# Full macaron block (two SwiGLU halves, dilated attention plus retention, adaLN) as hand-synchronised four-engine streams with a split-float32r weight ring

A Trainium2 kernel in raw Bass, reviewed for correctness before it was run.

## The reference

~~~python
import math
import jax, jax.numpy as jnp
from jax import lax
import numpy as np
D_MODEL = 2048
BATCH = 1
SEQ = 256
DEPTH = 1
MIX_WIDTH = D_MODEL
ATT_HEADS = 8
ATT_HEAD_DIM = (MIX_WIDTH // 2) // ATT_HEADS
ATT_WIDTH = ATT_HEADS * ATT_HEAD_DIM
DILATED_CONFIGS = ((128, 1), (512, 4), (2048, 16))
RET_HEADS = 8
RET_V_DIM = (MIX_WIDTH - ATT_WIDTH) // RET_HEADS
RET_K_DIM = RET_V_DIM // 2
RET_QK_WIDTH = RET_HEADS * RET_K_DIM
RET_WIDTH = RET_HEADS * RET_V_DIM
RET_CHUNK = 128
IN_WIDTHS = (ATT_WIDTH, ATT_WIDTH, ATT_WIDTH, RET_QK_WIDTH, RET_QK_WIDTH, RET_WIDTH, RET_WIDTH)
IN_WIDTH = sum(IN_WIDTHS)
IN_SPLITS = tuple(int(i) for i in np.cumsum(IN_WIDTHS)[:-1])
D_FF = ((8 * D_MODEL // 3 + 255) // 256) * 256
N_ADA = 9
EPS = 1e-6
kernel_name = 'hybrid_dilated_attn_retention_macaron_adaln'
def _rmsnorm(x, g):
    xf = x.astype(jnp.float32)
    y = xf * lax.rsqrt(jnp.mean(xf * xf, axis=-1, keepdims=True) + EPS)
    return (y * g.astype(jnp.float32)).astype(x.dtype)
def _modulate(h, shift, scale):
    return h * (1.0 + scale) + shift
def _swiglu(h, w_gate, w_up, w_down):
    return (jax.nn.silu(h @ w_gate) * (h @ w_up)) @ w_down
def _dilated_branch(q, k, v, window, dilation):
    b, s, h, dh = q.shape
    blk = window // dilation
    span = blk * dilation
    s_pad = -(-s // span) * span
    nb = s_pad // span
    pad = ((0, 0), (0, s_pad - s), (0, 0), (0, 0))
    def split(t):
        return jnp.pad(t, pad).reshape(b, nb, blk, dilation, h, dh)
    def with_prev(t):
        prev = jnp.pad(t, ((0, 0), (1, 0), (0, 0), (0, 0), (0, 0), (0, 0)))[:, :-1]
        return jnp.concatenate([prev, t], axis=2)
    qb = split(q)
    kk = with_prev(split(k))
    vv = with_prev(split(v))
    scores = jnp.einsum('bnqrhd,bnkrhd->bnrhqk', qb, kk).astype(jnp.float32) * (dh ** -0.5)
    qi = jnp.arange(blk)[:, None]
    kj = jnp.arange(2 * blk)[None, :]
    dist = qi + blk - kj
    band = (dist >= 0) & (dist <= blk)
    valid = band[None] & ((jnp.arange(nb)[:, None, None] > 0) | (kj >= blk)[None])
    scores = jnp.where(valid[:, None, None], scores, -jnp.inf)
    m = jnp.max(scores, axis=-1, keepdims=True)
    p = jnp.exp(scores - m)
    den = jnp.sum(p, axis=-1)
    o = jnp.einsum('bnrhqk,bnkrhd->bnqrhd', p, vv.astype(jnp.float32))
    o = o / jnp.transpose(den, (0, 1, 4, 2, 3))[..., None]
    lse = jnp.transpose(m[..., 0] + jnp.log(den), (0, 1, 4, 2, 3))
    o = o.reshape(b, s_pad, h, dh)[:, :s]
    lse = lse.reshape(b, s_pad, h)[:, :s]
    return o, lse
def _dilated_attention(q, k, v):
    outs, lses = [], []
    for window, dilation in DILATED_CONFIGS:
        o, lse = _dilated_branch(q, k, v, window, dilation)
        outs.append(o)
        lses.append(lse)
    w = jax.nn.softmax(jnp.stack(lses, axis=0), axis=0)
    return jnp.sum(w[..., None] * jnp.stack(outs, axis=0), axis=0)
def _rotate_every_two(t):
    t1 = t[..., ::2]
    t2 = t[..., 1::2]
    return jnp.stack([-t2, t1], axis=-1).reshape(t.shape)
def _retention(q, k, v, g):
    b, s, h, dk = q.shape
    dv = v.shape[-1]
    pos = jnp.arange(s, dtype=jnp.float32)
    angle = jnp.repeat(1.0 / (10000.0 ** jnp.linspace(0.0, 1.0, dk // 2, dtype=jnp.float32)), 2)
    theta = pos[:, None] * angle[None, :]
    cos = jnp.cos(theta)[None, :, None, :]
    sin = jnp.sin(theta)[None, :, None, :]
    q = q.astype(jnp.float32)
    k = k.astype(jnp.float32) * (dk ** -0.5)
    v = v.astype(jnp.float32)
    q = q * cos + _rotate_every_two(q) * sin
    k = k * cos + _rotate_every_two(k) * sin
    log_g = jnp.log(1.0 - 2.0 ** (-5.0 - jnp.arange(h, dtype=jnp.float32)))
    C = RET_CHUNK
    n = s // C
    qc = q.reshape(b, n, C, h, dk)
    kc = k.reshape(b, n, C, h, dk)
    vc = v.reshape(b, n, C, h, dv)
    idx = jnp.arange(C, dtype=jnp.float32)
    diff = idx[:, None] - idx[None, :]
    decay = jnp.where(diff[None] >= 0, jnp.exp(jnp.maximum(diff, 0.0)[None] * log_g[:, None, None]), 0.0)
    intra = jnp.einsum('bnihd,bnjhd->bnhij', qc, kc) * decay[None, None]
    intra = jnp.einsum('bnhij,bnjhe->bnihe', intra, vc)
    zeta = jnp.exp((C - 1.0 - idx)[None, :] * log_g[:, None])
    kv = jnp.einsum('bnjhd,bnjhe,hj->nbhde', kc, vc, zeta)
    g_chunk = jnp.exp(C * log_g)[None, :, None, None]
    def step(state, kv_c):
        return g_chunk * state + kv_c, state
    _, r_prev = lax.scan(step, jnp.zeros((b, h, dk, dv), jnp.float32), kv)
    xi = jnp.exp((idx + 1.0)[:, None] * log_g[None, :])
    cross = jnp.einsum('bnihd,nbhde->bnihe', qc, r_prev) * xi[None, None, :, :, None]
    o = (intra + cross).reshape(b, s, h, dv)
    mu = jnp.mean(o, axis=-1, keepdims=True)
    var = jnp.mean(jnp.square(o - mu), axis=-1, keepdims=True)
    o = ((o - mu) * lax.rsqrt(var + EPS)).reshape(b, s, h * dv)
    return o * jax.nn.silu(g.astype(jnp.float32))
def _token_mix(h, w_in, w_out):
    b, s, _ = h.shape
    proj = h @ w_in
    aq, ak, av, rq, rk, rv, rg = jnp.split(proj, IN_SPLITS, axis=-1)
    att = _dilated_attention(aq.reshape(b, s, ATT_HEADS, ATT_HEAD_DIM),
                             ak.reshape(b, s, ATT_HEADS, ATT_HEAD_DIM),
                             av.reshape(b, s, ATT_HEADS, ATT_HEAD_DIM)).reshape(b, s, ATT_WIDTH)
    ret = _retention(rq.reshape(b, s, RET_HEADS, RET_K_DIM),
                     rk.reshape(b, s, RET_HEADS, RET_K_DIM),
                     rv.reshape(b, s, RET_HEADS, RET_V_DIM), rg)
    y = jnp.concatenate([att, ret], axis=-1).astype(h.dtype)
    return y @ w_out
def setup_inputs(seed: int = 0) -> dict:
    key = jax.random.key(seed)
    ks = jax.random.split(key, 16)
    D = D_MODEL
    f32 = jnp.float32
    def nrm(k, shape, scale):
        return jax.random.normal(k, shape, f32) * scale
    def gain(k):
        return 1.0 + 0.01 * jax.random.normal(k, (DEPTH, D), f32)
    return {
        'x': jax.random.normal(ks[0], (BATCH, SEQ, D), f32),
        'c': jax.random.normal(ks[1], (BATCH, D), f32),
        'w_ada': nrm(ks[2], (DEPTH, D, N_ADA * D), 0.5 * D ** -0.5),
        'b_ada': nrm(ks[3], (DEPTH, N_ADA * D), 0.01),
        'g_ffn1': gain(ks[4]),
        'w1_gate': nrm(ks[5], (DEPTH, D, D_FF), D ** -0.5),
        'w1_up': nrm(ks[6], (DEPTH, D, D_FF), D ** -0.5),
        'w1_down': nrm(ks[7], (DEPTH, D_FF, D), D_FF ** -0.5),
        'g_mix': gain(ks[8]),
        'w_in': nrm(ks[9], (DEPTH, D, IN_WIDTH), D ** -0.5),
        'w_out': nrm(ks[10], (DEPTH, MIX_WIDTH, D), MIX_WIDTH ** -0.5),
        'g_ffn2': gain(ks[11]),
        'w2_gate': nrm(ks[12], (DEPTH, D, D_FF), D ** -0.5),
        'w2_up': nrm(ks[13], (DEPTH, D, D_FF), D ** -0.5),
        'w2_down': nrm(ks[14], (DEPTH, D_FF, D), D_FF ** -0.5),
        'g_final': 1.0 + 0.01 * jax.random.normal(ks[15], (D,), f32),
    }
def reference(x, c, w_ada, b_ada, g_ffn1, w1_gate, w1_up, w1_down, g_mix, w_in, w_out,
              g_ffn2, w2_gate, w2_up, w2_down, g_final):
    b = x.shape[0]
    for l in range(DEPTH):
        ada = (jax.nn.silu(c) @ w_ada[l] + b_ada[l]).reshape(b, N_ADA, 1, D_MODEL)
        sh1, sc1, gt1, sh2, sc2, gt2, sh3, sc3, gt3 = [ada[:, i] for i in range(N_ADA)]
        h = _modulate(_rmsnorm(x, g_ffn1[l]), sh1, sc1)
        x = x + 0.5 * gt1 * _swiglu(h, w1_gate[l], w1_up[l], w1_down[l])
        h = _modulate(_rmsnorm(x, g_mix[l]), sh2, sc2)
        x = x + gt2 * _token_mix(h, w_in[l], w_out[l])
        h = _modulate(_rmsnorm(x, g_ffn2[l]), sh3, sc3)
        x = x + 0.5 * gt3 * _swiglu(h, w2_gate[l], w2_up[l], w2_down[l])
    return _rmsnorm(x, g_final)
_drawn_inputs = setup_inputs
def setup_inputs(seed=0):
    import zlib
    import numpy as np
    out = dict(_drawn_inputs(seed))
    spreads = {}
    factors = {'b_ada': 5.944, 'g_ffn1': 8.0, 'g_mix': 8.0, 'g_ffn2': 8.0, 'g_final': 5.49}
    for name, (base, spread) in spreads.items():
        noise = np.random.default_rng([zlib.crc32(name.encode()), seed]).standard_normal(out[name].shape)
        drawn = base * np.exp(spread * noise) if base else spread * noise
        out[name] = __import__('jax').numpy.asarray(drawn.astype(out[name].dtype))
    for name, factor in factors.items():
        out[name] = (out[name] * factor).astype(out[name].dtype)
    return out
~~~

## The kernel

A first version; none has passed the check yet.

The kernel keeps the residual transposed in SBUF and streams all weights through a four-slot ring. ScalarE rounds each chunk to float32r and VectorE forms the remainder, so three fast matmuls give near-fp32 products. The adaLN projection runs as VectorE multiply-adds spread between weight chunks and is reduced by a ones matmul. The three dilated branches become one softmax weighted by a count table, and retention becomes one decay-weighted 256x256 product. Credit semaphores and per-phase offsets order everything without barriers.

~~~python
from contextlib import ExitStack
import numpy as np
import concourse.bass as bass
import concourse.mybir as mybir
F32 = mybir.dt.float32
F32R = mybir.dt.float32r
ALU = mybir.AluOpType
ACT = mybir.ActivationFunctionType
AX = mybir.AxisListType
P = 128
T = 256
D = 2048
DT = D // P
FF = 5632
GW = 512
NT = GW // P
KC = 2
CH = KC * GW
RING = 4
SETS = 2
HEADS = 8
DH = 128
DK = 64
MIX_IN = 6144
EPS = 1e-6
ATT_SCALE = DH ** -0.5
RET_SCALE = DK ** -0.5
NEG = -1.0e30
FA = 6
FB = FF // GW - FA
ADA_CHUNKS = DT // KC
ADA_STEPS = DT
ACC = 8
AQ, AK, AV, RQ, RK, RV, RG = 0, 8, 16, 24, 28, 32, 40
NORM_PARTS = 4
class Phase:
    def __init__(self, kind, bodies, kt, ada, reduce, norm=None):
        self.kind, self.bodies, self.ada, self.reduce, self.norm = kind, bodies, ada, reduce, norm
        self.group_chunks = kt // KC
        self.chunks = 2 * self.group_chunks
UP, DOWN, IN, OUT = "up", "down", "in", "out"
PHASES = [
    Phase(UP, FA, DT, 1, True, norm=0), Phase(DOWN, 2, FA * NT, 1, False),
    Phase(UP, FB, DT, 1, True), Phase(DOWN, 2, FB * NT, 2, True),
    Phase(IN, MIX_IN // GW // 2, DT, 1, True, norm=1), Phase(OUT, 2, DT, 2, True),
    Phase(UP, FA, DT, 0, False, norm=2), Phase(DOWN, 2, FA * NT, 0, False),
    Phase(UP, FB, DT, 0, False), Phase(DOWN, 2, FB * NT, 0, False),
]
MIX = 4
ADA_FIRST = 2 * D // GW
ADA_MIX = 1
def plan():
    rows, c, g, a, h, r = [], 0, 0, ADA_FIRST, 0, 0
    for i, p in enumerate(PHASES):
        rows.append((c, g, a, h, r))
        c += p.chunks * p.bodies
        g += 2 * p.bodies
        a += p.ada * p.bodies + (ADA_MIX if i == MIX else 0)
        h += p.bodies if p.kind == UP else 0
        r += 2 * p.bodies if p.kind in (DOWN, OUT) else 0
    rows.append((c, g, a, h, r))
    return [list(x) for x in zip(*rows)]
CHUNK0, GROUP0, ADA0, HID0, RES0 = plan()
NORM_AT = [i for i, p in enumerate(PHASES) if p.norm is not None] + [len(PHASES)]
REDUCED = [ADA_FIRST]
for _i, _p in enumerate(PHASES):
    REDUCED.append(ADA0[_i + 1] if _p.reduce else REDUCED[-1])
assert ADA0[-1] == 9 * D // GW and all(p.chunks % RING == 0 for p in PHASES)
assert all(ADA0[i + 1] - REDUCED[i] <= ACC for i in range(len(PHASES)))
def reductions(i):
    return 1 + sum(p.reduce for p in PHASES[:i + 1])
TABLE = [("ident", P), ("ones_mean", P), ("ones_col", 2), ("rotate", P), ("cos", T), ("sin", T),
         ("mask", 3 * P), ("count", 3 * P), ("decay", HEADS * T)]
def tables():
    i = np.arange(P)
    part = {"ident": np.eye(P), "ones_mean": np.full((P, P), 1.0 / D), "ones_col": np.ones((P, 2))}
    rotate = np.zeros((P, P))
    rotate[i[1::2], i[0::2]] = -1.0
    rotate[i[0::2], i[1::2]] = 1.0
    part["rotate"] = rotate
    angle = np.repeat(np.float32(1.0) / (np.float32(10000.0) ** np.linspace(0, 1, DK // 2, dtype=np.float32)), 2)
    theta = (angle[i % DK][:, None] * np.arange(T, dtype=np.float32)[None, :]).astype(np.float64)
    part["cos"], part["sin"] = np.cos(theta), np.sin(theta)
    dist = np.concatenate([i[:, None] - i[None, :], i[:, None] + P - i[None, :], i[:, None] - i[None, :]], 1)
    count = sum(((dist >= 0) & (dist <= window) & (dist % dilation == 0)).astype(float)
                for window, dilation in ((128, 1), (512, 4), (2048, 16)))
    part["mask"], part["count"] = np.where(count > 0, 0.0, NEG), count
    far = np.arange(T)[None, :] - i[:, None]
    log_g = np.log(1.0 - 2.0 ** (-5.0 - np.arange(HEADS)))
    part["decay"] = np.concatenate(
        [np.where(far >= 0, np.exp(np.maximum(far, 0) * lg) * RET_SCALE, 0.0) for lg in log_g], 1)
    return np.concatenate([part[n] for n, _ in TABLE], 1).astype(np.float32)
def build(nc, x_in_t, c_in_t, w_ada, b_ada_t, gains_t, w_all, table_t, out_t):
    with ExitStack() as ctx:
        def sb(name, shape, dt=F32):
            return ctx.enter_context(nc.sbuf_tensor(name, shape, dt))
        def sem(name):
            return ctx.enter_context(nc.semaphore(name))
        xs = sb("residual", [P, DT, T])
        xsp = sb("x_split", [P, DT, 2 * T], F32R)
        raw = sb("w_raw", [P, RING, CH])
        whi = sb("w_hi", [P, RING, CH], F32R)
        wlo = sb("w_lo", [P, RING, CH], F32R)
        araw = sb("ada_raw", [P, RING, CH])
        acc = sb("ada_acc", [P, ACC, GW])
        s0 = sb("scratch0", [P, NT, T])
        s1 = sb("scratch1", [P, NT, T])
        s2 = sb("scratch2", [P, NT, T])
        s3 = sb("scratch3", [P, NT, T])
        tab = sb("table", [P, table_t.shape[1]])
        ada = sb("ada", [P, 9 * DT])
        gain = sb("gains", [P, 4, DT])
        scl = sb("mod_scale", [P, DT])
        gate = sb("res_gate", [P, DT])
        cc = sb("cond", [P, 2, DT])
        credit = sb("credit", [P, 5])
        rms = s1[:, 2, :]
        var = s1[:, 3, 0:6 * HEADS].rearrange("p (a n) -> p a n", a=3)
        mv = s1[:, 3, 64:64 + 4 * HEADS].rearrange("p (n a) -> p n a", a=2)
        stats = s1[:, 3, 128:140].rearrange("p (n a) -> p n a", n=2)
        mx = sb("score_max", [P, 2, 2])
        nmx = sb("neg_max", [P, 2, 2])
        den = sb("den", [P, 2, 2])
        rden = sb("rden", [P, 2, 2])
        HID_BYTES = FA * NT * 2 * T * 4
        assert HID_BYTES == (MIX_IN // P) * T * 4
        top = (nc.sbuf_usable_end - HID_BYTES) // 32 * 32
        assert nc.sbuf_base <= top, (nc.sbuf_base, top)
        hid = nc.alloc_sbuf_tensor_at("hidden", [P, FA * NT, 2 * T], F32R, offset=top)
        proj = nc.alloc_sbuf_tensor_at("projections", [P, MIX_IN // P, T], F32, offset=top)
        ps = ctx.enter_context(nc.psum_tensor("banks", [P, 8, 512], F32))
        tb, at = {}, 0
        for name, n in TABLE:
            tb[name] = tab[:, at:at + n]
            at += n
        ident, ones_mean, ones_col, rotate = tb["ident"], tb["ones_mean"], tb["ones_col"], tb["rotate"]
        cos, sin, mask, count = tb["cos"], tb["sin"], tb["mask"], tb["count"]
        const_in = sem("const_in")
        x_loaded = sem("x_loaded")
        raw_in = [sem(f"raw_in{i}") for i in range(RING)]
        ada_in = [sem(f"ada_in{i}") for i in range(RING)]
        hi_ready = sem("hi_ready")
        lo_ready = sem("lo_ready")
        w_free = sem("w_free")
        ada_step = sem("ada_step")
        in_kept = sem("in_kept")
        silu_ready = sem("silu_ready")
        hid_f32 = sem("hid_f32")
        hid_hi = sem("hid_hi")
        hid_ready = sem("hid_ready")
        res_step = sem("res_step")
        c_ready = sem("c_ready")
        ada_sum = sem("ada_sum")
        ada_out = sem("ada_out")
        sq_ready = sem("sq_ready")
        part_ready = sem("part_ready")
        mean_ready = sem("mean_ready")
        inv_ready = sem("inv_ready")
        rms_ready = sem("rms_ready")
        scl_ready = sem("scl_ready")
        xn_ready = sem("xn_ready")
        mod_f32 = sem("mod_f32")
        mod_hi = sem("mod_hi")
        mod_ready = sem("mod_ready")
        dve_step = sem("dve_step")
        act_step = sem("act_step")
        v_turned = sem("v_turned")
        v_kept = sem("v_kept")
        g_silu = sem("g_silu")
        rot_done = sem("rot_done")
        rot_kept = sem("rot_kept")
        ra_done = sem("ra_done")
        ra_kept = sem("ra_kept")
        ro_done = sem("ro_done")
        ro_kept = sem("ro_kept")
        var_ready = sem("var_ready")
        std_ready = sem("std_ready")
        ro_norm = sem("ro_norm")
        rt_done = sem("rt_done")
        y_f32 = sem("y_f32")
        y_hi = sem("y_hi")
        y_ready = sem("y_ready")
        sc_done = sem("sc_done")
        sc_masked = sem("sc_masked")
        max_ready = sem("max_ready")
        exp_ready = sem("exp_ready")
        p_ready = sem("p_ready")
        pt_done = sem("pt_done")
        pt_kept = sem("pt_kept")
        ao_done = sem("ao_done")
        out_ready = sem("out_ready")
        out_stored = sem("out_stored")
        block = ctx.enter_context(nc.Block())
        def ahead_range(i, peeled):
            return range(PHASES[i].chunks - (RING if peeled else 0))
        def ahead(i, it, j):
            p = PHASES[i]
            return (it * p.chunks + (CHUNK0[i] + RING + j),
                    it * (p.chunks // RING) + (CHUNK0[i] + RING + j) // RING)
        def group_end(i, it, g):
            p = PHASES[i]
            return it * p.chunks + (RING + CHUNK0[i] + (g + 1) * p.group_chunks)
        def spread(total, j, n):
            return range(total * j // n, total * (j + 1) // n)
        def att_buf(s, h):
            flat = s[:, :, :].rearrange("p a t -> p (a t)")
            return flat[:, (h % 2) * 512:(h % 2) * 512 + 3 * P]
        def run_phases(eng, body, after):
            for i, p in enumerate(PHASES):
                last = i == len(PHASES) - 1
                with eng.Fori(0, p.bodies - 1 if last else p.bodies) as it:
                    body(i, p, it, False)
                if last:
                    body(i, p, p.bodies - 1, True)
                after(i, p)
        @block.sync
        def _(sp):
            def ada_chunk(group, k):
                sp.wait_ge(ada_step, group * ADA_STEPS + 2 * (k + 1))
                sp.dma_start(araw[:, k % RING, :], w_ada[bass.ds(group * ADA_CHUNKS + k, 1), :, :]
                             .rearrange("a p n -> (a p) n")).then_inc(ada_in[k % RING], 16)
            def w_chunk(number, slot):
                sp.wait_ge(lo_ready, number + 1)
                sp.dma_start(raw[:, slot, :], w_all[bass.ds(number, 1), :, :]
                             .rearrange("a p n -> (a p) n")).then_inc(raw_in[slot], 16)
            sp.dma_start(xs[:, :, :], x_in_t).then_inc(x_loaded, 16)
            sp.dma_start(cc[:, 0, :], c_in_t).then_inc(const_in, 16)
            sp.dma_start(ada[:, :], b_ada_t).then_inc(const_in, 16)
            sp.dma_start(gain[:, :, :], gains_t).then_inc(const_in, 16)
            sp.dma_start(tab[:, :], table_t).then_inc(const_in, 16)
            with sp.Fori(0, ADA_FIRST) as g:
                for k in range(ADA_CHUNKS):
                    ada_chunk(g, k)
            for q in range(RING):
                w_chunk(q, q)
            def body(i, p, it, peeled):
                for j in ahead_range(i, peeled):
                    w_chunk(ahead(i, it, j)[0], j % RING)
                    for s in spread(p.ada * ADA_CHUNKS, j, p.chunks):
                        ada_chunk(it * p.ada + (ADA0[i] + s // ADA_CHUNKS), s % ADA_CHUNKS)
            def after(i, p):
                if i == MIX:
                    for k in range(ADA_CHUNKS):
                        ada_chunk(ADA0[i + 1] - ADA_MIX, k)
            run_phases(sp, body, after)
            for q in range(4):
                sp.wait_ge(out_ready, q + 1)
                sp.dma_start(out_t[:, 4 * q:4 * q + 4, :], xs[:, 4 * q:4 * q + 4, :]).then_inc(out_stored, 16)
            sp.wait_ge(out_stored, 64)
        @block.scalar
        def _(act):
            def w_hi(number, uses, slot):
                act.wait_ge(raw_in[slot], uses * 16 + 16)
                act.wait_ge(w_free, number + 1)
                nc.scalar.copy(whi[:, slot, :], raw[:, slot, :]).then_inc(hi_ready, 1)
            def squares(n):
                if n == 0:
                    act.wait_ge(x_loaded, 16)
                else:
                    act.wait_ge(res_step, SETS + RES0[NORM_AT[n]])
                for q in range(NORM_PARTS):
                    nc.scalar.activation(proj[:, 4 * q:4 * q + 4, :], xs[:, 4 * q:4 * q + 4, :],
                                         ACT.Square).then_inc(sq_ready, 1)
            def root(n):
                act.wait_ge(inv_ready, n + 1)
                nc.scalar.activation(rms, s1[:, 1, :], ACT.Sqrt).then_inc(rms_ready, 1)
            def modulate(n):
                act.wait_ge(scl_ready, n + 1)
                for j in range(DT // 2):
                    act.wait_ge(xn_ready, 8 * n + j + 1)
                    if j >= 2:
                        act.wait_ge(mod_ready, 8 * n + j - 1)
                    h = 2 * (j % 2)
                    for t in range(2):
                        k = 2 * j + t
                        ins = nc.scalar.activation(s3[:, h + t, :], s2[:, h + t, :], ACT.Identity,
                                                   bias=ada[:, 3 * n * DT + k:3 * n * DT + k + 1],
                                                   scale=scl[:, k:k + 1])
                    ins.then_inc(mod_f32, 1)
                    act.wait_ge(mod_f32, 8 * n + j + 1)
                    nc.scalar.copy(xsp[:, 2 * j:2 * j + 2, 0:T], s3[:, h:h + 2, :]).then_inc(mod_hi, 1)
            def heads():
                def keep_v(m):
                    act.wait_ge(v_turned, m + 1)
                    nc.scalar.copy(proj[:, (RV + m) if m < 8 else (AV + m - 8), :],
                                   ps[:, m % 2, 0:T]).then_inc(v_kept, 1)
                for m in range(8):
                    keep_v(m)
                act.wait_ge(in_kept, SETS + 2 * PHASES[MIX].bodies)
                nc.scalar.activation(proj[:, RG:RG + 8, :], proj[:, RG:RG + 8, :], ACT.Silu).then_inc(g_silu, 1)
                for m in range(8, 16):
                    keep_v(m)
                for h in range(HEADS):
                    act.wait_ge(ro_done, h + 1)
                    nc.scalar.copy(proj[:, RV + h, :], ps[:, 6 + h % 2, 0:T]).then_inc(ro_kept, 1)
                act.wait_ge(var_ready, 1)
                nc.scalar.activation(var[:, 2, :], var[:, 1, :], ACT.Sqrt).then_inc(std_ready, 1)
                for h in range(HEADS):
                    act.wait_ge(y_f32, h + 1)
                    nc.scalar.copy(xsp[:, HEADS + h, 0:T], s3[:, h % 2, :]).then_inc(y_hi, 1)
                for s in range(HEADS + 2):
                    if s < HEADS:
                        act.wait_ge(max_ready, s + 1)
                        e = att_buf(s0, s)
                        nc.scalar.activation(e[:, 0:P], e[:, 0:P], ACT.Exp, bias=nmx[:, s % 2, 0:1])
                        nc.scalar.activation(e[:, P:3 * P], e[:, P:3 * P], ACT.Exp,
                                             bias=nmx[:, s % 2, 1:2]).then_inc(exp_ready, 1)
                    if 1 <= s <= HEADS:
                        h = s - 1
                        act.wait_ge(pt_done, h + 1)
                        if h >= 2:
                            act.wait_ge(ao_done, h - 1)
                        nc.scalar.copy(att_buf(s1, h), ps[:, 4 + h % 2, 0:3 * P]).then_inc(pt_kept, 1)
                    if s >= 2:
                        h = s - 2
                        act.wait_ge(ao_done, h + 1)
                        nc.scalar.copy(xsp[:, h, 0:T], ps[:, 6 + h % 2, 0:T]).then_inc(y_hi, 1)
            act.wait_ge(const_in, 64)
            nc.scalar.activation(cc[:, 1, :], cc[:, 0, :], ACT.Silu).then_inc(c_ready, 1)
            squares(0)
            root(0)
            for q in range(RING):
                w_hi(q, 0, q)
            modulate(0)
            def body(i, p, it, peeled):
                for j in ahead_range(i, peeled):
                    if p.kind == UP and j == p.group_chunks:
                        act.wait_ge(w_free, group_end(i, it, 0))
                        nc.scalar.activation(s1[:, :, :], ps[:, 0:NT, 0:T], ACT.Silu).then_inc(silu_ready, 1)
                    number, uses = ahead(i, it, j)
                    w_hi(number, uses, j % RING)
                if p.kind == UP:
                    act.wait_ge(hid_f32, it + (HID0[i] + 1))
                    nc.scalar.copy(hid[:, bass.ds(it * NT, NT), 0:T], s3[:, :, :]).then_inc(hid_hi, 1)
            def after(i, p):
                if i == MIX:
                    heads()
                if i + 1 < len(PHASES) and PHASES[i + 1].norm is not None:
                    n = PHASES[i + 1].norm
                    squares(n)
                    root(n)
                    modulate(n)
            run_phases(act, body, after)
            squares(3)
            root(3)
        @block.vector
        def _(dve):
            steps = [0]
            def then(ins):
                steps[0] += 1
                ins.then_inc(dve_step, 1)
                dve.wait_ge(dve_step, steps[0])
            def w_lo(number, slot):
                dve.wait_ge(hi_ready, number + 1)
                nc.vector.tensor_tensor(wlo[:, slot, :], raw[:, slot, :], whi[:, slot, :].bitcast(F32),
                                        ALU.subtract).then_inc(lo_ready, 1)
            def ada_mac(group, k, slot):
                chunk = k // KC
                src = araw[:, chunk % RING, (k % KC) * GW:(k % KC) * GW + GW]
                dst = acc[:, bass.ds(slot, 1), :].rearrange("p a n -> p (a n)")
                if k % KC == 0:
                    dve.wait_ge(ada_in[chunk % RING],
                                group * (16 * ADA_CHUNKS // RING) + (chunk // RING + 1) * 16)
                if k == 0:
                    nc.vector.tensor_scalar(dst, src, cc[:, 1, 0:1], None, ALU.mult).then_inc(ada_step, 1)
                else:
                    dve.wait_ge(ada_step, group * ADA_STEPS + (2 * RING + k))
                    nc.vector.scalar_tensor_tensor(out=dst, in0=src, scalar=cc[:, 1, k:k + 1], in1=dst,
                                                   op0=ALU.mult, op1=ALU.add).then_inc(ada_step, 1)
            def ada_keep(rnd, first, n):
                dve.wait_ge(ada_sum, rnd)
                c = slice(first * NT, (first + n) * NT)
                nc.vector.tensor_tensor(ada[:, c], ps[:, 1, 0:n * NT], ada[:, c], ALU.add).then_inc(ada_out, 1)
                dve.wait_ge(ada_out, rnd)
            def set_gate(layer, factor):
                c = slice((3 * layer + 2) * DT, (3 * layer + 3) * DT)
                then(nc.vector.tensor_scalar(gate[:, :], ada[:, c], factor, None, ALU.mult))
            def mean_squares(n):
                for q in range(NORM_PARTS):
                    dve.wait_ge(sq_ready, NORM_PARTS * n + q + 1)
                    nc.vector.tensor_reduce(s0[:, q, :], proj[:, 4 * q:4 * q + 4, :].rearrange("p a t -> p t a"),
                                            AX.X, ALU.add).then_inc(part_ready, 1)
                dve.wait_ge(mean_ready, n + 1)
                then(nc.vector.tensor_scalar(s1[:, 0, :], ps[:, 0, 0:T], EPS, None, ALU.add))
                nc.vector.reciprocal(s1[:, 1, :], s1[:, 0, :]).then_inc(inv_ready, 1)
            def modulate(n):
                c = slice((3 * n + 1) * DT, (3 * n + 2) * DT)
                nc.vector.scalar_tensor_tensor(out=scl[:, :], in0=ada[:, c], scalar=1.0, in1=gain[:, n, :],
                                               op0=ALU.add, op1=ALU.mult).then_inc(scl_ready, 1)
                dve.wait_ge(rms_ready, n + 1)
                def lo(j):
                    dve.wait_ge(mod_hi, 8 * n + j + 1)
                    h = 2 * (j % 2)
                    nc.vector.tensor_tensor(xsp[:, 2 * j:2 * j + 2, T:2 * T], s3[:, h:h + 2, :],
                                            xsp[:, 2 * j:2 * j + 2, 0:T].bitcast(F32),
                                            ALU.subtract).then_inc(mod_ready, 1)
                for j in range(DT // 2):
                    if j >= 2:
                        dve.wait_ge(mod_f32, 8 * n + j - 1)
                    h = 2 * (j % 2)
                    for t in range(2):
                        ins = nc.vector.tensor_tensor(s2[:, h + t, :], xs[:, 2 * j + t, :], rms, ALU.mult)
                    ins.then_inc(xn_ready, 1)
                    if j >= 1:
                        lo(j - 1)
                lo(DT // 2 - 1)
            def take_group(i, p, it, g):
                if p.kind == UP and g == 0:
                    return
                dve.wait_ge(w_free, group_end(i, it, g))
                r = ps[:, NT * g:NT * g + NT, 0:T]
                if p.kind == UP:
                    dve.wait_ge(silu_ready, it + (HID0[i] + 1))
                    nc.vector.tensor_tensor(s3[:, :, :], s1[:, :, :], r, ALU.mult).then_inc(hid_f32, 1)
                elif p.kind == IN:
                    nc.vector.tensor_copy(proj[:, bass.ds(it * 2 * NT + g * NT, NT), :], r).then_inc(in_kept, 1)
                else:
                    for n in range(NT):
                        tile = it * 2 * NT + (g * NT + n)
                        x = xs[:, bass.ds(tile, 1), :].rearrange("p a t -> p (a t)")
                        ins = nc.vector.scalar_tensor_tensor(out=x, in0=r[:, n, :], scalar=gate[:, bass.ds(tile, 1)],
                                                             in1=x, op0=ALU.mult, op1=ALU.add)
                    ins.then_inc(res_step, 1)
            def hid_lo(i, it):
                dve.wait_ge(hid_hi, it + (HID0[i] + 1))
                tiles = bass.ds(it * NT, NT)
                nc.vector.tensor_tensor(hid[:, tiles, T:2 * T], s3[:, :, :], hid[:, tiles, 0:T].bitcast(F32),
                                        ALU.subtract).then_inc(hid_ready, 1)
            def retention():
                for j in range(4):
                    dve.wait_ge(rot_done, j + 1)
                    if j >= 1:
                        dve.wait_ge(rot_kept, j)
                    for t in range(2):
                        x = proj[:, RQ + 2 * j + t, :]
                        nc.vector.tensor_tensor(s0[:, t, :], x, cos, ALU.mult)
                        ins = nc.vector.tensor_tensor(s1[:, t, :], ps[:, 2 + j % 2, t * T:t * T + T], sin, ALU.mult)
                    then(ins)
                    nc.vector.tensor_tensor(proj[:, RQ + 2 * j:RQ + 2 * j + 2, :], s0[:, 0:2, :], s1[:, 0:2, :],
                                            ALU.add).then_inc(rot_kept, 1)
                for s in range(HEADS + 1):
                    if s < HEADS:
                        dve.wait_ge(ra_done, s + 1)
                        if s >= 2:
                            dve.wait_ge(ro_done, s - 1)
                        a, bank = att_buf(s2, s), 4 + s % 2
                        dec = tb["decay"][:, s * T:s * T + T]
                        nc.vector.tensor_tensor(a[:, 0:T], ps[:, bank, 0:T], dec, ALU.mult)
                        nc.vector.tensor_tensor(a[:, T:T + P], ps[:, bank, T:T + P], dec[:, 0:P],
                                                ALU.mult).then_inc(ra_kept, 1)
                    if s >= 1:
                        h = s - 1
                        dve.wait_ge(ro_kept, h + 1)
                        nc.vector.bn_stats(stats[:, 0, :], proj[:, RV + h, 0:P])
                        then(nc.vector.bn_stats(stats[:, 1, :], proj[:, RV + h, P:T]))
                        nc.vector.bn_aggr(mv[:, 2 * h, :], stats[:, 0, :])
                        then(nc.vector.bn_aggr(mv[:, 2 * h + 1, :], stats[:, 1, :]))
                then(nc.vector.tensor_scalar(var[:, 0, :], mv[:, :, 1], EPS, None, ALU.add))
                nc.vector.reciprocal(var[:, 1, :], var[:, 0, :]).then_inc(var_ready, 1)
                dve.wait_ge(std_ready, 1)
                def norm(h):
                    for t in range(2):
                        o = proj[:, RV + h, t * P:t * P + P]
                        ins = nc.vector.tensor_scalar(o, o, mv[:, 2 * h + t, 0:1], var[:, 2, 2 * h + t:2 * h + t + 1],
                                                      ALU.subtract, ALU.mult)
                    ins.then_inc(ro_norm, 1)
                norm(0)
                dve.wait_ge(g_silu, 1)
                for s in range(HEADS + 1):
                    if s + 1 < HEADS:
                        norm(s + 1)
                    if s < HEADS:
                        dve.wait_ge(rt_done, s + 1)
                        if s >= 2:
                            dve.wait_ge(y_ready, s - 1)
                        nc.vector.tensor_tensor(s3[:, s % 2, :], ps[:, 2 + s % 2, 0:T], proj[:, RG + s, :],
                                                ALU.mult).then_inc(y_f32, 1)
                    if s >= 1:
                        h = s - 1
                        dve.wait_ge(y_hi, h + 1)
                        nc.vector.tensor_tensor(xsp[:, HEADS + h, T:2 * T], s3[:, h % 2, :],
                                                xsp[:, HEADS + h, 0:T].bitcast(F32), ALU.subtract).then_inc(y_ready, 1)
            def attention():
                for s in range(HEADS + 3):
                    if s < HEADS:
                        dve.wait_ge(sc_done, s + 1)
                        if s >= 2:
                            dve.wait_ge(pt_done, s - 1)
                        e = att_buf(s0, s)
                        nc.vector.scalar_tensor_tensor(out=e, in0=ps[:, s % 2, 0:3 * P], scalar=ATT_SCALE, in1=mask,
                                                       op0=ALU.mult, op1=ALU.add).then_inc(sc_masked, 1)
                        dve.wait_ge(sc_masked, s + 1)
                        nc.vector.tensor_reduce(mx[:, s % 2, 0:1], e[:, 0:P], AX.X, ALU.max)
                        then(nc.vector.tensor_reduce(mx[:, s % 2, 1:2], e[:, P:3 * P], AX.X, ALU.max))
                        nc.vector.tensor_scalar(nmx[:, s % 2, :], mx[:, s % 2, :], -1.0, None,
                                                ALU.mult).then_inc(max_ready, 1)
                        for k in range(2 * s, 2 * s + 2):
                            ada_mac(ADA0[MIX + 1] - ADA_MIX, k, ADA0[MIX + 1] - ADA_MIX - REDUCED[MIX])
                    if 1 <= s <= HEADS:
                        h = s - 1
                        dve.wait_ge(exp_ready, h + 1)
                        e = att_buf(s0, h)
                        for b, cut in enumerate((slice(0, P), slice(P, 3 * P))):
                            ins = nc.vector.tensor_tensor_reduce(e[:, cut], e[:, cut], count[:, cut], 1.0, 0.0, ALU.mult,
                                                                 ALU.add, den[:, h % 2, b:b + 1])
                        then(ins)
                        then(nc.vector.reciprocal(rden[:, h % 2, :], den[:, h % 2, :]))
                        for b, cut in enumerate((slice(0, P), slice(P, 3 * P))):
                            ins = nc.vector.tensor_scalar(e[:, cut], e[:, cut], rden[:, h % 2, b:b + 1], None, ALU.mult)
                        ins.then_inc(p_ready, 1)
                    if s >= 3:
                        h = s - 3
                        dve.wait_ge(y_hi, HEADS + h + 1)
                        nc.vector.tensor_tensor(xsp[:, h, T:2 * T], ps[:, 6 + h % 2, 0:T],
                                                xsp[:, h, 0:T].bitcast(F32), ALU.subtract).then_inc(y_ready, 1)
            nc.vector.memset(credit[:, 0:1], 0.0).then_inc(lo_ready, RING)
            nc.vector.memset(credit[:, 1:2], 0.0).then_inc(w_free, RING)
            nc.vector.memset(credit[:, 2:3], 0.0).then_inc(ada_step, 2 * RING)
            nc.vector.memset(credit[:, 3:4], 0.0).then_inc(in_kept, SETS)
            nc.vector.memset(credit[:, 4:5], 0.0).then_inc(res_step, SETS)
            mean_squares(0)
            dve.wait_ge(c_ready, 1)
            with dve.Fori(0, ADA_FIRST) as g:
                for k in range(ADA_STEPS):
                    ada_mac(g, k, g)
            ada_keep(1, 0, ADA_FIRST)
            for q in range(RING):
                w_lo(q, q)
            modulate(0)
            def body(i, p, it, peeled):
                for j in ahead_range(i, peeled):
                    if j == p.group_chunks:
                        take_group(i, p, it, 0)
                    w_lo(ahead(i, it, j)[0], j % RING)
                    for s in spread(p.ada * ADA_STEPS, j, p.chunks):
                        ada_mac(it * p.ada + (ADA0[i] + s // ADA_STEPS), s % ADA_STEPS,
                                it * p.ada + (ADA0[i] - REDUCED[i] + s // ADA_STEPS))
                take_group(i, p, it, 1)
                if p.kind == UP:
                    hid_lo(i, it)
            def after(i, p):
                if i == MIX:
                    retention()
                    attention()
                if p.reduce:
                    ada_keep(reductions(i), REDUCED[i], REDUCED[i + 1] - REDUCED[i])
                if i == 0:
                    set_gate(0, 0.5)
                if i == MIX:
                    set_gate(1, 1.0)
                if i == MIX + 1:
                    set_gate(2, 0.5)
                if i + 1 < len(PHASES) and PHASES[i + 1].norm is not None:
                    mean_squares(PHASES[i + 1].norm)
                    modulate(PHASES[i + 1].norm)
            run_phases(dve, body, after)
            mean_squares(3)
            dve.wait_ge(rms_ready, 4)
            for k in range(DT):
                ins = nc.vector.scalar_tensor_tensor(out=xs[:, k, :], in0=xs[:, k, :], scalar=gain[:, 3, k:k + 1],
                                                     in1=rms, op0=ALU.mult, op1=ALU.mult)
                if k % 4 == 3:
                    ins.then_inc(out_ready, 1)
        @block.tensor
        def _(pe):
            def group_chunk(slot, x, k0, bank, last_k):
                for k in range(k0, k0 + KC):
                    for n in range(NT):
                        at = (k - k0) * GW + n * P
                        o, hi, lo = ps[:, bank + n, 0:T], whi[:, slot, at:at + P], wlo[:, slot, at:at + P]
                        nc.tensor.matmul(o, hi, x[:, k, 0:T], start=(k == 0), stop=False)
                        nc.tensor.matmul(o, hi, x[:, k, T:2 * T], start=False, stop=False)
                        ins = nc.tensor.matmul(o, lo, x[:, k, 0:T], start=False, stop=(k == last_k))
                return ins
            def ada_sums(total, n):
                pe.wait_ge(ada_step, 2 * RING + total * ADA_STEPS)
                for m in range(n):
                    for t in range(NT):
                        ins = nc.tensor.matmul(ps[:, 1, m * NT + t:m * NT + t + 1], acc[:, m, t * P:t * P + P],
                                               ones_col[:, 0:1], start=True, stop=True)
                ins.then_inc(ada_sum, 1)
            def mean(n):
                for q in range(NORM_PARTS):
                    pe.wait_ge(part_ready, NORM_PARTS * n + q + 1)
                    ins = nc.tensor.matmul(ps[:, 0, 0:T], ones_mean, s0[:, q, :], start=(q == 0),
                                           stop=(q == NORM_PARTS - 1))
                ins.then_inc(mean_ready, 1)
            def heads():
                pe.wait_ge(in_kept, SETS + 2 * PHASES[MIX].bodies)
                for j in range(4):
                    if j >= 2:
                        pe.wait_ge(rot_kept, j - 1)
                    x = proj[:, RQ + 2 * j:RQ + 2 * j + 2, :].rearrange("p a t -> p (a t)")
                    nc.tensor.matmul(ps[:, 2 + j % 2, :], rotate, x, start=True, stop=True).then_inc(rot_done, 1)
                for m in range(16):
                    v = proj[:, (RV + m) if m < 8 else (AV + m - 8), :]
                    if m >= 2:
                        pe.wait_ge(v_kept, m - 1)
                    for t in range(2):
                        ins = nc.tensor.transpose(ps[:, m % 2, t * P:t * P + P], v[:, t * P:t * P + P], ident)
                    ins.then_inc(v_turned, 1)
                pe.wait_ge(rot_kept, 4)
                for s in range(HEADS + 1):
                    if s < HEADS:
                        if s >= 2:
                            pe.wait_ge(ra_kept, s - 1)
                        rows = slice(DK * (s % 2), DK * (s % 2) + DK)
                        q, k = proj[rows, RQ + s // 2, :], proj[rows, RK + s // 2, :]
                        bank = 4 + s % 2
                        nc.tensor.matmul(ps[:, bank, 0:T], k[:, 0:P], q, start=True, stop=True)
                        nc.tensor.matmul(ps[:, bank, T:T + P], k[:, P:T], q[:, P:T], start=True,
                                         stop=True).then_inc(ra_done, 1)
                    if s >= 1:
                        h = s - 1
                        pe.wait_ge(ra_kept, h + 1)
                        pe.wait_ge(v_kept, h + 1)
                        if h >= 2:
                            pe.wait_ge(ro_kept, h - 1)
                        a, v, bank = att_buf(s2, h), proj[:, RV + h, :], 6 + h % 2
                        nc.tensor.matmul(ps[:, bank, 0:P], a[:, 0:P], v[:, 0:P], start=True, stop=True)
                        nc.tensor.matmul(ps[:, bank, P:T], a[:, P:T], v[:, 0:P], start=True, stop=False)
                        nc.tensor.matmul(ps[:, bank, P:T], a[:, T:T + P], v[:, P:T], start=False,
                                         stop=True).then_inc(ro_done, 1)
                for h in range(HEADS):
                    pe.wait_ge(ro_norm, h + 1)
                    if h >= 2:
                        pe.wait_ge(y_f32, h - 1)
                    for t in range(2):
                        ins = nc.tensor.transpose(ps[:, 2 + h % 2, t * P:t * P + P], proj[:, RV + h, t * P:t * P + P],
                                                  ident)
                    ins.then_inc(rt_done, 1)
                pe.wait_ge(v_kept, 16)
                pe.wait_ge(ra_kept, HEADS)
                pe.wait_ge(ro_kept, HEADS)
                for s in range(HEADS + 2):
                    if s < HEADS:
                        if s >= 2:
                            pe.wait_ge(sc_masked, s - 1)
                        q, k = proj[:, AQ + s, :], proj[:, AK + s, :]
                        nc.tensor.matmul(ps[:, s % 2, 0:P], q[:, 0:P], k[:, 0:P], start=True, stop=True)
                        nc.tensor.matmul(ps[:, s % 2, P:3 * P], q[:, P:T], k, start=True,
                                         stop=True).then_inc(sc_done, 1)
                    if 1 <= s <= HEADS:
                        h = s - 1
                        pe.wait_ge(p_ready, h + 1)
                        if h >= 2:
                            pe.wait_ge(pt_kept, h - 1)
                        e = att_buf(s0, h)
                        for b in range(3):
                            ins = nc.tensor.transpose(ps[:, 4 + h % 2, b * P:b * P + P], e[:, b * P:b * P + P], ident)
                        ins.then_inc(pt_done, 1)
                    if s >= 2:
                        h = s - 2
                        pe.wait_ge(pt_kept, h + 1)
                        if h >= 2:
                            pe.wait_ge(y_ready, HEADS + h - 1)
                        pt, v, bank = att_buf(s1, h), proj[:, AV + h, :], 6 + h % 2
                        nc.tensor.matmul(ps[:, bank, 0:T], v[:, 0:P], pt[:, 0:T], start=True, stop=False,
                                         skip_group_check=True)
                        nc.tensor.matmul(ps[:, bank, P:T], v[:, P:T], pt[:, T:T + P], start=False, stop=True,
                                         skip_group_check=True).then_inc(ao_done, 1)
                pe.wait_ge(y_ready, 2 * HEADS)
            pe.wait_ge(const_in, 64)
            mean(0)
            ada_sums(ADA_FIRST, ADA_FIRST)
            def set_out(i, bodies, g):
                if PHASES[i].kind == UP:
                    pe.wait_ge(hid_f32 if g else silu_ready, bodies + HID0[i])
                elif PHASES[i].kind == IN:
                    pe.wait_ge(in_kept, bodies * 2 + (SETS - 1 + g))
                else:
                    pe.wait_ge(res_step, bodies * 2 + (SETS - 1 + g + RES0[i]))
            def body(i, p, it):
                x = hid if p.kind == DOWN else xsp
                for g in range(2):
                    if i > 0:
                        set_out(i - 1, PHASES[i - 1].bodies, g)
                    set_out(i, it, g)
                    for j in range(p.group_chunks):
                        c = g * p.group_chunks + j
                        pe.wait_ge(lo_ready, it * p.chunks + (RING + CHUNK0[i] + c + 1))
                        if p.norm is not None and g == 0:
                            pe.wait_ge(mod_ready, 8 * p.norm + j + 1)
                        if p.kind == DOWN and g == 0 and j in (0, p.group_chunks - 2):
                            pe.wait_ge(hid_ready, HID0[i] - (j == 0))
                        group_chunk(c % RING, x, KC * j, NT * g, KC * p.group_chunks - 1).then_inc(w_free, 1)
            for i, p in enumerate(PHASES):
                with pe.Fori(0, p.bodies) as it:
                    body(i, p, it)
                if i == MIX:
                    heads()
                if p.reduce or (i + 1 < len(PHASES) and PHASES[i + 1].norm is not None) or i == len(PHASES) - 1:
                    for g in range(SETS):
                        set_out(i, p.bodies, g)
                if p.reduce:
                    ada_sums(REDUCED[i + 1], REDUCED[i + 1] - REDUCED[i])
                    pe.wait_ge(ada_out, reductions(i))
                if i + 1 < len(PHASES) and PHASES[i + 1].norm is not None:
                    mean(PHASES[i + 1].norm)
            mean(3)
def chunks(w):
    k, n = w.shape
    return w.reshape(k // (KC * P), KC, P, n // GW, GW).transpose(3, 0, 2, 1, 4).reshape(n // GW, k // (KC * P), P, CH)
def columns(v):
    return np.ascontiguousarray(v.reshape(-1, P).T)
def weights_in_order(w1_gate, w1_up, w1_down, w_in, w_out, w2_gate, w2_up, w2_down):
    total = sum(p.chunks * p.bodies for p in PHASES)
    flat = np.empty((total, P, CH), np.float32)
    at = 0
    def put(part):
        nonlocal at
        part = part.reshape(-1, P, CH)
        flat[at:at + len(part)] = part
        at += len(part)
    def swiglu(gate, up, down):
        gate, up, down = chunks(gate), chunks(up), chunks(down)
        cut = FA * NT // KC
        for first, last in ((0, FA), (FA, FA + FB)):
            for g in range(first, last):
                put(gate[g])
                put(up[g])
            put(down[:, :cut] if first == 0 else down[:, cut:])
    swiglu(w1_gate, w1_up, w1_down)
    put(chunks(w_in))
    put(chunks(w_out))
    swiglu(w2_gate, w2_up, w2_down)
    return flat
def kernel(x, c, w_ada, b_ada, g_ffn1, w1_gate, w1_up, w1_down, g_mix, w_in, w_out,
           g_ffn2, w2_gate, w2_up, w2_down, g_final):
    import concourse.bacc as _bacc
    from concourse.bass_utils import run_bass_kernel_spmd as _run
    nc = _bacc.Bacc("TRN2", target_bir_lowering=False, num_devices=1)
    arrays = {
        "x_t": np.ascontiguousarray(x[0].T.reshape(DT, P, T).transpose(1, 0, 2)),
        "c_t": columns(c[0]),
        "w_ada_chunks": chunks(w_ada[0]).reshape(-1, P, CH),
        "b_ada_t": columns(b_ada[0]),
        "gains_t": np.stack([columns(g_ffn1[0]), columns(g_mix[0]), columns(g_ffn2[0]), columns(g_final)], 1),
        "w_chunks": weights_in_order(w1_gate[0], w1_up[0], w1_down[0], w_in[0], w_out[0], w2_gate[0], w2_up[0],
                                     w2_down[0]),
        "tables": tables(),
    }
    args = [nc.dram_tensor(name, a.shape, F32, kind="ExternalInput").ap() for name, a in arrays.items()]
    out = nc.dram_tensor("out_t", (P, DT, T), F32, kind="ExternalOutput").ap()
    build(nc, *args, out)
    r = _run(nc, [arrays], core_ids=[0])
    got = r.results[0]["out_t"]
    return np.ascontiguousarray(got.transpose(1, 0, 2).reshape(D, T).T)[None]
~~~

## The check

The check is the build for the chip, then a run in the instruction-level simulator with its race detector on. The run must end, and the outputs must be finite and agree with the reference within bounds. The ways it can end:

A. it passes
B. a data race: two accesses to the same memory (SBUF, PSUM or DRAM) that nothing orders, a PSUM bank conflict among them
C. a semaphore race: a wait that different increments can meet, or an increment or clear that is not ordered with a wait and can change what the wait sees
D. deadlock or hang: instructions wait on each other for ever, whether the build finds the cycle, the simulator stops, or the run times out
E. NaN or inf turns up in an output or on the way
F. wrong values: finite, but they differ from the reference by more than the check allows
G. a read of memory that was never written or still holds another tile's data, or an access out of bounds
H. the build refuses the kernel: no space, an operand or instruction that the hardware rules do not allow, or a check of the builder such as low-precision accumulation
I. the chip stops the program with an error

## The review, before the run

**Weight ring.** There are 656 chunks, and each phase's chunk count is a multiple of 4, so `j % RING` equals the chunk number mod 4.
- SP reloads `raw` on `lo_ready >= number + 1`. With the credit of 4, that means `w_lo(number-4)` is done.
- ACT overwrites `whi` on `w_free >= number + 1`, so PE has finished chunk number-4. `wlo` inherits this through `hi_ready`.
- Each `raw_in` semaphore has one DMA in flight.
- `w_free` takes increments from DVE (credit) and PE. PE's first comes only after `lo_ready >= 5`, later than the credit in DVE order, so no wait is ambiguous.

**adaLN stream.** Group g, chunk 4 waits for 16g+10, which is 8 credits plus two steps past the group start. Each step after the first waits for its predecessor through `2 * RING + k`. Accumulator slots per reduction are 8, 6, 7, 4, 7, 4, all within `ACC`. Group 31 runs inside attention in slot 6. SP may lead or trail DVE by a step or two, but its `w_chunk` needs only the `w_lo` four chunks back, so no cycle forms.

**PSUM.** Group 0 uses banks 0–3 and group 1 banks 4–7.
- `set_out` waits for the previous reader: in DOWN, body 1, g=0 needs `res_step` 3, which is 2 credits plus one group.
- The first `ada_sums` has no `ada_out` wait on PE, but `lo_ready >= 5` follows `ada_keep` in DVE order.
- In `heads`, the pairs 0/1, 2/3, 4/5 and 6/7 are each guarded two heads back. Before attention, PE waits `v_kept` 16, `ra_kept` 8 and `ro_kept` 8.
- ACT and DVE both read bank 6+h%2, in sequence through `y_hi`. PE reuses it on `y_ready >= HEADS + h - 1`.
- The overlapping attention accumulation starts over 0:T and adds into P:T, so the written bits are set.

**Aliases.** `hid` and `proj` share bytes. Squares wait for `res_step` (10, 14, 22), after PE's last read of `hid`. `var` and `mv` lie under `att_buf(s1, 1)`, but the first write there follows `p_ready`, which comes after every `norm`. `rms` in `s1[:, 2]` is overwritten by Silu only after all eight `mod_ready` of that norm.

**Same-engine hazards.** Scalar operands and reductions go through `then` or a self-wait (`sc_masked`, `ada_out`, `mod_f32`). `then` is never called inside a `Fori`, so its Python count is sound. The `s3` rewrite after `hid_lo` is ordered through `lo_ready`, PE and `w_free`.

**Deadlock.** In attention trip s, DVE needs `sc_done` s+1, which PE issues before waiting on `p_ready`. It also needs `pt_done` s-1, `exp_ready` s and `y_hi` HEADS+s-2, all of which come from trips that depend only on DVE trip s-1. DOWN waits `hid_ready` 5 then 6 at chunk 10, matching tiles 20–23. The last phase is peeled by four chunks on the three feeding engines.

**Mathematics.**
- The count table reproduces the branches: distance up to 128, multiples of 4, multiples of 16. Weighting branches by their log-sum-exp equals summing count·exp.
- `rotate` gives -x[m+1] on even rows and x[m-1] on odd rows.
- Chunked retention collapses to gamma^(i-j).
- Gate columns are reduced before each `set_gate`. Masked entries give exp = 0, and each row keeps a unit term, so no NaN appears.
- Score spread near 64 is demanding, but the hi/lo split leaves about fp32 error.

**Least trusted: space and builder rules.** The stack is 147456 bytes of large tensors, 14880 of table and about 1250 of small ones. With 49152 for `hidden` this is about 212736, against 212992 (208 KiB): roughly 256 bytes of slack for builder constants, guarded by `assert nc.sbuf_base <= top`. Credits use compute increments of 4, 8 and 2 (`.then_inc(ada_step, 2 * RING)`), where the Trainium skill's overview page speaks of compute semaphores stepping by 1. `gate[:, bass.ds(tile, 1)]` is a pointer scalar at a register offset. Nothing in the code shows any of these refused.

Chances: A 59%, B 7%, C 4%, D 4%, E 1%, F 8%, G 2%, H 14%, I 1%.

Forecast: A

## The result

The version passed the check.

## Why

The run shows only that the whole version passes. The ordering below is read from the code.

**Weight ring.** The 656 chunks go through four slots. Because `p.chunks % RING == 0` is asserted for each phase, `j % RING` stays equal to the chunk number mod 4.
- SP reloads `raw` after `sp.wait_ge(lo_ready, number + 1)`. With four credits, that means the subtract of chunk number-4 has completed, and ACT's read came before it.
- ACT rewrites `whi` after `act.wait_ge(w_free, number + 1)`, so PE has completed chunk number-4.
- One more credit on `w_free` would let ACT overwrite weights that PE may still be reading.

**adaLN stream.** Each step after a group's first waits for its predecessor: `dve.wait_ge(ada_step, group * ADA_STEPS + (2 * RING + k))`. Without that wait, the in-place accumulation would rely on the Vector engine's program order alone. Slots start again only after `ada_keep` has waited for `ada_sum`. The group counts per reduction are 8, 6, 7, 4, 7 and 4, all within `ACC` = 8. The gate columns for layers 0, 1 and 2 lie in groups 8–11, 20–23 and 32–35. Reductions have reached 14, 32 and 36 groups when the respective `set_gate` runs.

**Loads reached through another engine.** DVE never waits for `const_in` or `x_loaded`. It reads `cc` and `ada` after `dve.wait_ge(c_ready, 1)`, and ACT raises `c_ready` only after `act.wait_ge(const_in, 64)`. It reads `xs` after `rms_ready`, and ACT's squares had waited for `x_loaded`. The four constant loads share a semaphore safely because both waits on it, ACT's and PE's, are for all 64.

**Shared bytes.** `hid` and `proj` overlay each other. Before norms 1 and 3, squares wait for `res_step` 10 and 22, after the last DOWN matmul. Before norm 2 they wait for 14, after OUT, and the head reads of `proj` finished earlier in PE order. A wait one lower would let Square start before the last group's DVE update of `xs`.

Within `heads`, V is turned in place: ACT writes back only after `act.wait_ge(v_turned, m + 1)`. The retention result replaces V only after `ro_done`.

**PSUM.** Each weight group holds four open accumulations in four separate banks, so one group's start cannot clear another's written bits. Attention starts over `0:T` and then adds into `P:T`, where the bits are already set. ACT and DVE both read bank `6 + h % 2`, but DVE waits for `y_hi` first. PE returns to that bank after `pe.wait_ge(y_ready, HEADS + h - 1)`.

**No cycle.** In attention trip s, DVE needs `pt_done` s-1, `exp_ready` s and `y_hi` HEADS+s-2. The p values and maxima behind these come from DVE trip s-1 or earlier. PE issues the scores of a trip before it waits for `p_ready` in that trip.

**Numbers.** The count table merges the three branches exactly, because weighting by log-sum-exp gives one softmax over count times exp. The projections keep hi·hi, hi·lo and lo·hi. Using only hi would leave rounding error in scores whose spread the review puts near 64. Whether that would miss the bound was not run.

**Not settled.** The output error is not printed, so the numerical margin is unknown. The free space is not printed either: the estimate of 256 bytes rests on a 208 KiB limit, and the run confirms only that `assert nc.sbuf_base <= top` held. No run with a part removed is shown, so the effects of the slips named above are derived and not measured.

## On a chip

The run was in a simulator, so accuracy on silicon stays open. The Trainium skill's page "ScalarE: Activation LUTs" says that Exp and Sqrt are table approximations, with Exp measured up to 165 ULP off, and this kernel applies Exp to widely spread scores and Sqrt in every norm. How float32r rounds on silicon, on which the hi/lo split depends, and any timing are also not run; nothing shown settles them.

## The review in hindsight

The forecast was right. What supported it was counting four of the five credit semaphores against their waits in numbers (`in_kept` was not counted): "ACT overwrites `whi` on `w_free >= number + 1`, so PE has finished chunk number-4", and the trip-by-trip argument for the attention loop.

There are three gaps.
- "Squares wait for `res_step` (10, 14, 22), after PE's last read of `hid`" is true as written, but for 14 it names a holder that no longer matters. At that point the bytes belong to `proj`, whose last PE readers are in `heads`; the order still holds.
- Two live hazards were passed over: the in-place rewrites of V in `heads`, and DVE's reads of loaded tensors without its own wait on the loads. Both close, through `v_turned` and `ro_done`, and through `c_ready` and `rms_ready`.
- "the hi/lo split leaves about fp32 error" was stated without a number.

The doubt over credit increments of 2, 4 and 8 was reasonable to raise, since the skill speaks of steps of 1. The pass shows that the build and the simulator accept them.

## What to carry to other kernels

In a hand-synchronised ring, write each wait as "which earlier use has finished" with the credits subtracted, and confirm that slot index and chunk number stay in step across every phase boundary. When one engine reads loaded data without waiting for the load, find the semaphore that passes the wait on through another engine. For two tensors laid over the same bytes, list the last access on each engine separately at each changeover, because it can differ from phase to phase. Keep accumulations that are open at the same time in separate PSUM banks, since a starting matmul clears the written bits of its whole bank in the quadrants it writes.
